# A change to a kernel

A Trainium2 kernel in raw Bass. Each change is traced through the code before it is run; then its result is given, and at the end why.

## The inputs

From the reference program:

~~~python
D_MODEL = 1024
BATCH = 1
SEQ = 256
DEPTH = 2
CHUNK = 64
HEAD_DIM = 64
ROT_DIM = HEAD_DIM // 4
ROPE_THETA = 500000.0
N_HEADS_A = 6
N_HEADS_B = 5
N_HEADS_C = 5
WIDTH_A = N_HEADS_A * HEAD_DIM
WIDTH_B = N_HEADS_B * HEAD_DIM
WIDTH_C = N_HEADS_C * HEAD_DIM
MIX_WIDTH = WIDTH_A + WIDTH_B + WIDTH_C
IDX_HEADS = 8
IDX_DIM = 64
TOPK_MAX = 256
PREV_CHUNKS = 8
BAND = (PREV_CHUNKS + 1) * CHUNK
REL_CLIP = 128
Q_BLOCK = 128
N_BRANCH = 3
FFN_HIDDEN = -(-8 * D_MODEL // (3 * 256)) * 256
RMS_EPS = 1e-6
FORGET_BIAS_LO = 2.0
FORGET_BIAS_HI = 6.0
SPLIT_SIZES = (WIDTH_A, WIDTH_A, WIDTH_A, IDX_HEADS * IDX_DIM, IDX_DIM, IDX_HEADS,
               3 * WIDTH_B, 3 * WIDTH_C, N_HEADS_C, N_BRANCH * D_MODEL)
IN_WIDTH = sum(SPLIT_SIZES)
N_MIXERS = 2
MOBA_HEADS = 16
MOBA_BLOCK = 256
MOBA_TOPK = 3
MOBA_Q_CHUNK = 32
DIL_GROUPS = ((128, 1), (512, 4), (2048, 16))
DIL_HEADS_PER_GROUP = 4
DIL_HEADS = DIL_HEADS_PER_GROUP * len(DIL_GROUPS)
DIL_BLOCK = 128
def setup_inputs(seed=0):
    out = dict(first_inputs(seed))
    for name, value in second_inputs(seed + 1).items():
        if name != "x":
            out[name + "_2"] = value
    return out
def setup_inputs(seed=0):
    import zlib
    import numpy as np
    out = dict(_drawn_inputs(seed))
    spreads = {}
    factors = {'ada_b': 3.32, 'norm1_g': 3.155}
    for name, (base, spread) in spreads.items():
        noise = np.random.default_rng([zlib.crc32(name.encode()), seed]).standard_normal(out[name].shape)
        drawn = base * np.exp(spread * noise) if base else spread * noise
        out[name] = __import__('jax').numpy.asarray(drawn.astype(out[name].dtype))
    for name, factor in factors.items():
        out[name] = (out[name] * factor).astype(out[name].dtype)
    return out
~~~

## The kernel

This version passes the check below. Parts that the changes do not touch are left out, as marked.

~~~python
from contextlib import ExitStack
import numpy as np
import concourse.bass as bass
from concourse import mybir
F32 = mybir.dt.float32
F32R = mybir.dt.float32r
I32 = mybir.dt.int32
ALU = mybir.AluOpType
ACT = mybir.ActivationFunctionType
AX_X = mybir.AxisListType.X
P = 128
S = 256
NT = S // P
D = 1024
KT = D // P
CW = 512
DEPTH = 2
DH = 64
CHUNK = 64
HA, HB, HC, HI = 6, 5, 5, 8
FFN = 2816
DFF = 4096
REL = 128
MOBA_H, DIL_H = 16, 12
DIL = ((128, 1), (512, 4), (2048, 16))
TOPK = S // 4
ALPHA = (2.0 * DEPTH) ** 0.25
RMS_EPS, LN_EPS = 1e-6, 1e-5
SCALE = DH ** -0.5
NEG = -1e30
IDX_OUT = -1e38
PICKED = -3e38
QA, KA, VA = 0, HA * DH, 2 * HA * DH
QI = 3 * HA * DH
KI = QI + HI * DH
WI = KI + DH
QB = WI + HI
QC = QB + HB * DH
KB, KC = QB + 2 * HB * DH, QB + 3 * HB * DH
VB, VC = QB + 4 * HB * DH, QB + 5 * HB * DH
FC = VC + HC * DH
GATE = FC + HC
# ... lines 43 to 62 stand in the diff
NPR, NU = 7, 3
FIRST_BANK = {(0, 2): 0, (0, 0): 1, (0, 3): 0, (0, 1): 1}
ADA_HOME = (("gates",) * 8 + ("mod",) * 2 + ("masks",) * 2, ("masks",) * 6 + ("gates",) * 4 + ("masks",) * 2)
NH = 5
NV = 5
UNIT_K = 2
SPLIT = 4
BRANCHES = ((0, "C"), (1, "C"), (0, "B"), (0, "A"), (1, "B"), (1, "A"))
BRANCH_K = {"A": (0, (0, 1, 2)), "B": (3, (0, 1, 2)), "C": (5, (3, 4, 5))}
BRANCH_TURNS = {21: 0, 23: 1, 24: 2, 25: 3}
def constants():
    p = np.arange(P)[:, None]
    k = np.arange(S)[None, :]
    d = P + p - k
    parts = [("ident", np.eye(P)), ("ones", np.ones((P, P))), ("eps", np.tile(np.array([[RMS_EPS, LN_EPS]]), (P, 1)))]
    rot = DH // 4
    inv = np.float32(500000.0) ** (-np.arange(0, rot, 2, dtype=np.float32) / np.float32(rot))
    parts.append(("inv", np.tile(inv.astype(np.float32)[None], (P, 1))))
    parts += [("causal", np.where(d >= 0, 0.0, NEG))]
    parts += [("band", np.where(k // CHUNK <= (P + p) // CHUNK, 0.0, NEG))]
    parts.append(("tri", np.where(P + p <= np.arange(3 * P)[None, :], 1 / SCALE, 0.0)))
    inv2 = (1.0 / (np.float32(10000.0) ** (np.arange(0, DH, 2, dtype=np.float32) / np.float32(DH)))).astype(np.float32)
    for t in range(NT):
        ang = ((t * P + p).astype(np.float32) * inv2[None]).astype(np.float32).astype(np.float64)
        parts.append((f"cc{t}", np.concatenate([np.cos(ang), np.cos(ang)], 1)))
        parts.append((f"ss{t}", np.concatenate([-np.sin(ang), np.sin(ang)], 1)))
    for g, (window, dil) in enumerate(DIL):
        parts.append((f"dil{g}", np.where((d >= 0) & (d <= window) & (d % dil == 0), 0.0, NEG)))
    at, cols = {}, 0
    for name, a in parts:
        at[name] = (cols, cols + a.shape[1])
        cols += a.shape[1]
    return np.concatenate([a for _, a in parts], 1).astype(np.float32), at
class Signal:
    def __init__(self, sem, name, book):
        self.sem, self.name, self.known, self.new = sem, name, book[0], book[1]
        self.count = 0
    def mark(self, event):
        self.count += 1
        self.new[self.name, event] = self.count
        return 1
    def at(self, event):
        return self.known[self.name, event] if self.known else 1
def plan():
    chunks, stream = [], []
    count = {"w": 0, "ada": 0, "vec": 0}
    pair = [0]
    def chunk(key, src, row0, ktiles, col0, ncols, steps=None):
        c = dict(key=key, kind="gemm", pair=pair[0] % 2, ncols=ncols, units=[])
        pair[0] += 1
        for k0 in range(0, ktiles, UNIT_K):
            n = min(UNIT_K, ktiles - k0)
            u = dict(kind="w", index=count["w"], n=n, ncols=ncols, src=(src, row0 + k0 * P, n, col0, ncols))
            u["tiles"] = [[(k0 + i, i)] for i in range(n)] if steps is None else steps[k0 // UNIT_K]
            count["w"] += 1
            c["units"].append(u)
        chunks.append(c)
        return c
    def vec(name, src, col0, ncols=CW):
        v = dict(kind="vec", index=count["vec"], name=name, src=(src, col0, ncols), ncols=ncols)
        count["vec"] += 1
        return v
    def ada(l, c):
        units = []
        for i in range(KT // UNIT_K):
            units.append(dict(kind="ada", index=count["ada"], l=l, c=c, i=i))
            count["ada"] += 1
        return dict(key=("ada", l, c), kind="ada", units=units, bank=FIRST_BANK.get((l, c), c % 2))
    def norm1_g(l, half):
        return vec(("norm1_g", l, half), ("norm1_g", l), half * CW)
    def ada_vecs(l, c):
        vs = [vec(("ada_b", l, c), ("ada_b", l), c * CW)]
        if c in (2, 3):
            vs.append(norm1_g(l, c - 2))
        if c in (8, 9):
            vs.append(vec(("norm2_g", l, c - 8), ("norm2_g", l), (c - 8) * CW))
        return vs
    def put(c, vec_args=None):
        stream.extend(c["units"][:-1])
        if vec_args:
            stream.append(vec(*vec_args))
        stream.append(c["units"][-1])
    def phase(parts, adas, summed=True, lead=0, tail=0):
        units = [(l, c, n) for l, c in adas for n in range(KT // UNIT_K)]
        made = {}
        total = sum(-(-args[3] // UNIT_K) for _, args in parts) - lead - tail
        seen = sent = 0
        for vec_args, args in parts:
            done = []
            c = chunk(*args)
            for n, u in enumerate(c["units"]):
                if vec_args and n == len(c["units"]) - 1:
                    stream.append(vec(*vec_args))
                stream.append(u)
                seen += 1
                while sent * total < (seen - lead) * len(units) and sent < len(units):
                    l, a, i = units[sent]
                    if i == 0:
                        made[l, a] = ada(l, a)
                    last_ = i == KT // UNIT_K - 1
                    if last_ and summed:
                        stream.extend(ada_vecs(l, a))
                    stream.append(made[l, a]["units"][i])
                    if last_:
                        done.append(made[l, a])
                    sent += 1
            if summed:
                chunks.extend(done)
        return list(made.values())
    scale0, shift0, scale1, shift1 = first = [ada(0, c) for c in (2, 0, 3, 1)]
    chunks.extend(first)
    stream.extend(scale0["units"] + [norm1_g(0, 0)] + shift0["units"])
# ... lines 175 to 182 stand in the diff
            stream.extend(c0["units"][0:2] + scale1["units"] + [norm1_g(0, 1)] + c1["units"][0:1] + shift1["units"][0:2])
            stream.extend(c1["units"][1:2] + shift1["units"][2:4])
            for c, v in ((c0, vec0), (c1, vec1)):
                stream.extend((c["units"][2], vec(*v), c["units"][3]))
            phase(parts[2:], [(l, c) for c in (4, 5, 6, 7)])
        else:
            phase(parts, [(l, c) for c in (6, 7, 8, 9)], lead=6)
        parts = []
        for j in range(N_GATE):
            parts.append(((("b_gate", l, j), ("b_in", l), GATE + j * CW), (("gate", l, j), ("w_in", l), 0, KT, GATE + j * CW, CW)))
        late = phase(parts, [(l, 8), (l, 9)] if l == 0 else [], summed=False)
        for cc, b in BRANCHES:
            k0, at = BRANCH_K[b]
            put(chunk(("branch", l, cc, b), ("w_branch", l), k0 * P, 3, cc * CW, CW,
                      steps=[[[(at[0], 0)], [(at[1], 1)]], [[(at[2], 0)]]]))
        for cc in range(D // CW):
            put(chunk(("wout", l, cc), ("w_out", l), 0, KT, cc * CW, CW))
            if cc == 0:
                for a in late:
                    stream.extend(ada_vecs(*a["key"][1:]))
                chunks.extend(late)
        parts = []
        for j in range(-(-FFN // CW)):
            n = min(CW, FFN - j * CW)
            parts.append((None, (("ffg", l, j), ("w_ffn_in", l), 0, KT, j * CW, n)))
            parts.append((None, (("ffu", l, j), ("w_ffn_in", l), 0, KT, FFN + j * CW, n)))
        if l + 1 < DEPTH:
            parts.append((None, (("ffo", l, 0), ("w_ffn_out", l), 0, FFN // P, 0, CW)))
            phase(parts, [(l, 10), (l, 11)] + [(l + 1, c) for c in range(6)], lead=SPLIT, tail=3)
        else:
            phase(parts, [(l, 10), (l, 11)], lead=SPLIT, tail=8)
        for cc in range(1 if l + 1 < DEPTH else 0, D // CW):
            put(chunk(("ffo", l, cc), ("w_ffn_out", l), 0, FFN // P, cc * CW, CW))
    stream.extend(vec(("final_g", h), ("final_g",), h * CW) for h in range(2))
    for i in range(2):
        heads = (MOBA_H, DIL_H)[i]
        w = 3 * heads * DH
        for j in range(-(-w // CW)):
            n = min(CW, w - j * CW)
            put(chunk(("qkv", i, j), (("moba_w_qkv", "dil_w_qkv")[i],), 0, KT, j * CW, n))
        for cc in range(2):
            put(chunk(("wo", i, cc), (("moba_w_o", "dil_w_o")[i],), 0, heads * DH // P, cc * CW, CW))
        stream.extend(vec((v, i, h), (v, i), h * CW) for h in range(2) for v in ("ln_mix_g", "ln_mix_b"))
        for j in range(DFF // CW):
            put(chunk(("mi", i, j), ("mlp_w_in", i), 0, KT, j * CW, CW))
        for cc in range(2):
            put(chunk(("mo", i, cc), ("mlp_w_out", i), 0, DFF // P, cc * CW, CW))
        stream.extend(vec((v, i, h), (v, i), h * CW) for h in range(2) for v in ("ln_mlp_g", "ln_mlp_b"))
    for n, v in enumerate(v for v in stream if v["kind"] == "vec"):
        v["index"] = n
    for kind in ("ada", "w"):
        for n, u in enumerate(u for u in stream if u["kind"] == kind):
            u["index"] = n
    last = {}
    for c in chunks:
        place = c["pair"] if c["kind"] == "gemm" else ("ada", c["bank"])
        c["before"] = last.get(place)
        last[place] = c["key"]
    return chunks, stream
def heads_one():
    out = [dict(kind="I", h=h, q=QI + h * DH, k=KI) for h in range(HI)]
    out += [dict(kind="B", h=h, q=QB + h * DH, k=KB + h * DH, v=VB + h * DH, o=(HA + h) * DH) for h in range(HB)]
    out += [dict(kind="C", h=h, q=QC + h * DH, k=KC + h * DH, v=VC + h * DH, o=(HA + HB + h) * DH) for h in range(HC)]
    out += [dict(kind="A", h=h, q=QA + h * DH, k=KA + h * DH, v=VA + h * DH, o=h * DH) for h in range(HA)]
    return out
def heads_two(i):
    n = (MOBA_H, DIL_H)[i]
    kind = "MD"[i]
    return [dict(kind=kind, h=h, q=h * DH, k=(n + h) * DH, v=(2 * n + h) * DH, o=h * DH) for h in range(n)]
def build(nc, dram, out, cat, book):
    with ExitStack() as ctx:
        program(nc, ctx, dram, out, cat, book)
def program(nc, ctx, dram, out, cat, book):
    chunks, stream = plan()
    by_key = {c["key"]: c for c in chunks}
    vec_of = {i["name"]: i for i in stream if i["kind"] == "vec"}
    ring = [i for i in stream if i["kind"] != "vec"]
    w_ring = [i for i in ring if i["kind"] == "w"]
    for n, i in enumerate(w_ring):
        i["slot"], i["turn"] = n % NR, n // NR
        i["evicts"] = w_ring[n - NR] if n >= NR else None
    ada_ring = [i for i in ring if i["kind"] == "ada"]
    first_homes = ("rows",) * NPR + ("gates",) * NG + ("upper",) * NU
    def home_of(u):
        n = ada_ring.index(u)
        return first_homes[n] if n < len(first_homes) else ADA_HOME[u["l"]][u["c"]]
    for home, size in (("gates", NG), ("masks", NC), ("mod", 1), ("rows", NPR), ("upper", NU)):
        last_in = {}
        mine = [i for i in ada_ring if home_of(i) == home]
        for n, i in enumerate(mine):
            i["home"], i["slot"], i["turn"] = home, n % size, n // size
            i["evicts"] = last_in.get(n % size)
            last_in[n % size] = i
    plan_at = [-(-nc.sbuf_base // 64) * 64]
    top = []
    def place(name, shape, dt=F32, at=None):
        size = int(np.prod(shape[1:])) * 4
        offset = plan_at[0] if at is None else at
        if at is None:
            plan_at[0] += -(-size // 32) * 32
        top.append(offset + size)
# ... lines 284 to 287 left out
    HT, turned_at = place("turned", [P, KT + 1, 2, S], F32R)
# ... lines 289 to 292 left out
    PROJ, union = place("proj_rows", [P, NT, PROJ_W])
# ... lines 294 to 296 left out
    assert NPR * UNIT_K * CW <= NT * PROJ_W
# ... lines 298 to 300 left out
    one_end = union + max(FFN // P * 2 * S * 4 + 2 * NT * CW * 4, NT * (PROJ_W + 3 * D) * 4)
# ... lines 302 to 306 left out
        t, at = place(name, shape, at=free_at[0])
# ... lines 308 to 346 left out
    COND, CT = small(KT), small(KT)
# ... lines 348 to 352 left out
    SHIFT = ZN[:, 0:KT]
# ... lines 354 to 424 left out
    def freed_by(vec):
# ... lines 426 to 430 left out
        if what in ("ada_b", "b_in", "b_gate"):
            return drained, ({"ada_b": "ada", "b_in": "proj", "b_gate": "gate"}[what], *ix)
# ... lines 433 to 435 left out
    def _(sp):
        sp.dma_start(COND, dram["c"].rearrange("b (p k) -> (b p) k", p=P)).then_inc(c_in, 16)
        sp.dma_start(CON[:, 0:n_early], dram["constants"][:, 0:n_early]).then_inc(const_in, 16)
        for item in stream:
            if item["kind"] == "vec":
                n = item["index"]
                if n >= NV:
                    signal_, event = freed_by(vectors[n - NV])
                    sp.wait_ge(signal_.sem, signal_.at(event))
                (name, *ix), col0, ncols = item["src"]
                a = dram[name]
                row = (a[ix[0]:ix[0] + 1, :] if ix else a.rearrange("(a n) -> a n", a=1))[:, col0:col0 + ncols]
                sp.dma_start(VEC[:, n % NV, 0:ncols], row.to_broadcast([P, ncols])).then_inc(vec_in[n % NV], 16)
                continue
            old = item["evicts"]
            if old is not None and old["kind"] == "w":
                sp.wait_ge(lo_ready.sem, lo_ready.at((old["index"], old["n"] - 1)))
            elif old is not None:
                sp.wait_ge(ada_done_by(old).sem, ada_done_by(old).at(old["index"]))
            if item["kind"] == "ada":
                l, c, i = item["l"], item["c"], item["i"]
                if (l, c, i) == (1, 6, 0):
                    sp.wait_ge(drained.sem, drained.at(("ffo", 0, 1)))
                if (l, c, i) in ((0, 10, 0), (1, 10, 0)):
                    sp.wait_ge(unit_used.sem, unit_used.at(last_unit["branch", l, 1, "B"]))
                if (l, c, i) == (0, 4, 0):
                    sp.dma_start(CON[:, n_early:n_const], dram["constants"][:, n_early:n_const]).then_inc(late_const_in, 16)
                if (l, c, i) == (0, 0, 0):
                    sp.dma_start(X[:, :, :], dram["x"][0].rearrange("(t p) d -> p t d", p=P)).then_inc(x_in, 16)
                src = dram["ada_w"][l].rearrange("(p k) n -> p k n", p=P)[:, i * UNIT_K:(i + 1) * UNIT_K, c * CW:(c + 1) * CW]
                sp.dma_start(ada_raw(item), src).then_inc(ada_in[item["home"]][item["slot"]], 16)
            else:
                src, row0, n, col0, ncols = item["src"]
                a = tile_rows(src)[row0:row0 + n * P, col0:col0 + ncols].rearrange("(k p) n -> p k n", p=P)
                key = item["index"]
                if key == dil_at:
                    sp.wait_ge(masked.sem, masked.at((DEPTH - 1, HI + HB + HC - 1)))
                    a0, b0 = cat["dil0"][0], cat["dil2"][1]
                    sp.dma_start(DILM[:, :, :], dram["constants"][:, a0:b0].rearrange("p (g k) -> p g k", g=3)).then_inc(dil_in, 16)
                sp.dma_start(RAW[:, item["slot"], 0:n, 0:ncols], a).then_inc(raw_in[item["slot"]], 16)
        for t in range(NT):
            if t == 0:
                sp.wait_ge(rows.sem, rows.at(("h", ("end2", 1), 0, 1)))
            else:
                sp.wait_ge(vec_used.sem, vec_used.at(("ln_mlp_b", 1, 1)))
            sp.dma_start(out[0, t * P:(t + 1) * P, :], X[:, t, :]).then_inc(out_in, 16)
        sp.wait_ge(out_in, 16 * NT)
    @block.gpsimd
    def _(pool):
        def gain_rows(half):
            pool.wait_ge(x_in, 16)
            g = vec_ready(pool, ("norm1_g", 0, half))
            cols = slice(half * CW, (half + 1) * CW)
            for t in range(NT):
                ins = pool.tensor_tensor(O[:, t, cols], X[:, t, cols], g, ALU.mult)
            ins.then_inc(gained.sem, gained.mark(half))
        first_gate = by_key["gate", 0, 0]["units"][0]["index"]
        pooled = [i for i in ada_ring if i["home"] == "mod"]
        def modulation_sum(u):
            pool.wait_ge(ada_in["mod"][0], 16 * (u["turn"] + 1))
            total = MOD[:, u["c"] * CW:(u["c"] + 1) * CW]
            for k in range(UNIT_K):
                kt = u["i"] * UNIT_K + k
                part = ada_raw(u)[:, k, :]
                ins = pool.tensor_scalar(part if kt else total, part, COND[:, kt:kt + 1], None, ALU.mult)
                if kt:
                    ins.then_inc(pool_chain.sem, pool_chain.mark(("scaled", u["c"], kt)))
                    pool.wait_ge(pool_chain.sem, pool_chain.at(("scaled", u["c"], kt)))
                    ins = pool.tensor_tensor(total, total, part, ALU.add)
                if k < UNIT_K - 1:
                    ins.then_inc(pool_chain.sem, pool_chain.mark(("added", u["c"], kt)))
                    pool.wait_ge(pool_chain.sem, pool_chain.at(("added", u["c"], kt)))
            ins.then_inc(ada_pooled.sem, ada_pooled.mark(u["index"]))
            pool.wait_ge(ada_pooled.sem, ada_pooled.at(u["index"]))
        pool.memset(FIRST[32:64, CW:2 * CW], 0.0).then_inc(cleared.sem, cleared.mark("shift"))
        pool.memset(FIRST[32:64, 2 * CW:4 * CW], 1.0 / 32).then_inc(cleared.sem, cleared.mark("ones"))
        pool.wait_ge(cleared.sem, cleared.at("ones"))
        gain_rows(0)
        pool.wait_ge(rows.sem, rows.at("cond"))
        for u in (i for i in ring if i["kind"] == "w"):
            s, n, w = u["index"] % NH, u["n"], u["ncols"]
            if u["index"] == 2:
                gain_rows(1)
            pool.wait_ge(hi_ready.sem, hi_ready.at(u["index"]))
# ... lines 520 to 526 stand in the diff
        todo = [c for c in chunks]
        def pair_free(c):
            what, i, *half = c["before"]
            if half == [1] and what in ("wo", "mo") or c["before"] == ("ffo", 1, 1):
                pe.wait_ge(vec_used.sem, vec_used.at(("final_g", 1) if what == "ffo" else ({"wo": "ln_mix_b", "mo": "ln_mlp_b"}[what], i, 1)))
                return
            if c["before"][0] == "mi":
                pe.wait_ge(act_side.sem, act_side.at(("relu", *c["before"][1:])))
            else:
                pe.wait_ge(drained.sem, drained.at(c["before"]))
        def unit(c, i, A, tiles=range(NT), between=None):
            u = c["units"][i]
            if i == 0 and tiles[0] == 0 and c["before"] is not None:
                pair_free(c)
            s, w = u["index"] % NH, u["ncols"]
            nt = [(a, b) for tile in u["tiles"] for a, b in tile]
            for t in tiles:
                for m, (a, b) in enumerate(nt):
                    if m and between:
                        between()
                    if t == tiles[0]:
                        pe.wait_ge(lo_ready.sem, lo_ready.at((u["index"], b)))
                    xs = A[:, a, :, t * P:(t + 1) * P]
                    passes = ((0, HI_), (0, LO), (1, HI_))
                    for q, (part, W) in enumerate(passes):
                        ins = pe.matmul(BANK[2 * c["pair"] + t][:, 0:w], xs[:, part, :], W[:, s, b, 0:w],
                                        start=(i == 0 and m == 0 and q == 0),
                                        stop=(i == len(c["units"]) - 1 and m == len(nt) - 1 and q == 2))
            if tiles[-1] == NT - 1:
                ins.then_inc(unit_used.sem, unit_used.mark(u["index"]))
            elif i == len(c["units"]) - 1:
                ins.then_inc(product.sem, product.mark(("first tile", c["key"])))
        def ending(A, following=None):
            c = todo.pop(0)
            n = len(c["units"])
            for i in range(n - SPLIT):
                unit(c, i, A)
            for t in range(NT):
                for i in range(max(0, n - SPLIT), n):
                    last = following is not None and (t, i) == (NT - 1, n - 1)
                    unit(c, i, A, (t,), (lambda: turn_tile(*following[:2], 0, following[2])) if last else None)
            if following is not None:
                turn_tile(*following[:2], 1, following[2])
        def turn_tile(tag, src, n, ready):
            t, half = n // 2, n % 2
            if n >= 2:
                pe.wait_ge(turned_lo.sem, turned_lo.at((tag, "tile", n - 2)))
            signal_, event = ready(t, half)
            pe.wait_ge(signal_.sem, signal_.at(event))
            for j in range(4):
                ins = pe.transpose(BANK[(TQ, TP)[n % 2]][:, j * P:(j + 1) * P],
                                   src[:, t, (4 * half + j) * P:(4 * half + j + 1) * P], con("ident"))
            ins.then_inc(turned.sem, turned.mark((tag, "tile", n)))
        def beginning(tag, src, ready, A):
            c = todo.pop(0)
            assert len(c["units"]) == SPLIT
            for i in range(SPLIT):
                pe.wait_ge(turned_lo.sem, turned_lo.at((tag, "tile", i // 2)))
                unit(c, i, A, (0,))
                if i >= 2:
                    turn_tile(tag, src, i, ready)
            for i in range(SPLIT):
                pe.wait_ge(turned_lo.sem, turned_lo.at((tag, "tile", 2 + i // 2)))
                unit(c, i, A, (1,))
        def ada_sum(c):
            _, l, n = c["key"]
            if c["before"] is not None and c["before"][1:] not in FIRST_BANK:
                pair_free(c)
            by = ada_done_by(c["units"][-1])
            pe.wait_ge(by.sem, by.at(c["units"][-1]["index"]))
            pe.matmul(BANK[SB_[c["bank"]]][:, :], con("ones"), MOD[:, n * CW:(n + 1) * CW],
                      start=True, stop=True).then_inc(product.sem, product.mark(c["key"]))
        def gemms(A, n=None, until=None):
            while todo and (todo[0]["key"][0] in until or todo[0]["kind"] == "ada"):
                c = todo.pop(0)
                if c["kind"] == "ada":
                    ada_sum(c)
                else:
                    for i in range(len(c["units"])):
                        unit(c, i, A)
        def turn(tag, src, groups, n, ready, ntiles=KT):
# ... lines 608 to 620 left out
        def turn_and_start(tag, src, ready, A, ntiles=KT, turned_before=0, between=None):
# ... lines 622 to 729 left out
        for l in range(DEPTH):
# ... lines 731 to 756 left out
            gemms(HT, until=("proj",))
            heads = heads_one()
            pe.wait_ge(drained.sem, drained.at(("proj", l, N_PROJ - 1)))
# ... lines 760 to 777 left out
            def branch_unit(l, cc, b, u):
                pe.wait_ge(turned_lo.sem, turned_lo.at((("o", l), {"C": (1, 0), "B": (2, 1), "A": (3, 4)}[b][u])))
                unit(by_key["branch", l, cc, b], u, HT if b == "A" else BT)
# ... lines 781 to 795 left out
            while todo[0]["key"][0] in ("gate", "branch"):
# ... lines 797 to 799 left out
            for cc, b in ((0, "B"), (0, "A"), (1, "B")):
                for u in range(2):
                    branch_unit(l, cc, b, u)
            ready = lambda g: (drained, ("branch", l, g // 2, "A"))
# ... lines 804 to 863 left out
    def _(act):
# ... lines 865 to 872 left out
                    act.wait_ge(unit_used.sem, unit_used.at(u["index"] - NH))
                act.activation(HI_[:, s, 0:n, 0:w], RAW[:, u["slot"], 0:n, 0:w], ACT.Copy)\
                    .then_inc(hi_ready.sem, hi_ready.mark(u["index"]))
# ... lines 876 to 878 left out
        def turn_hi(tag, A, ntiles=KT, order=None, part=slice(None)):
# ... lines 880 to 933 left out
        def heads_hi(l, n):
            act.wait_ge(turned.sem, turned.at((("o", l), n)))
            for (A, k, nk, lo, hi), at in turned_parts(n):
                ins = act.activation(A[lo:hi, k:k + nk, 0, :], BANK[TQ][lo:hi, at * S:(at + nk) * S].rearrange("p (k s) -> p k s", k=nk), ACT.Copy)
# ... lines 938 to 1004 left out
        for l in range(DEPTH):
# ... lines 1006 to 1012 left out
            for j in range(N_PROJ):
                prep_chunk(("proj", l, j))
                if j == 3:
                    prep_chunk(("proj", l, j), NH + 2)
# ... lines 1017 to 1042 left out
            for cc, b in BRANCHES[2:]:
                if (cc, b) == (1, "A"):
                    turn_hi(("y", l), AT, part=slice(0, 2))
                prep_chunk(("branch", l, cc, b), 3)
# ... lines 1047 to 1098 left out
    def _(dve):
# ... lines 1100 to 1123 left out
        def ada_upto(n):
            while ada_done[0] < len(ada_units) and ada_units[ada_done[0]][0] < n:
# ... lines 1126 to 1134 left out
                for k in range(UNIT_K):
# ... lines 1136 to 1144 left out
                    total = MOD[:, cols] if kt == KT - 1 else partial
# ... lines 1146 to 1149 left out
        def ada_drain(key):
# ... lines 1151 to 1154 left out
            ada_drained.append(key)
# ... lines 1156 to 1174 left out
        def turn_lo(tag, A, ntiles=KT, order=None, part=slice(None)):
# ... lines 1176 to 1204 left out
        def first_rows(half):
# ... lines 1206 to 1212 left out
            ada_drained.append(scale)
        def first_shift(half):
# ... lines 1215 to 1217 left out
            ada_drained.append(shift)
# ... lines 1219 to 1279 left out
        def attention(tag, heads, mask_of, weave, pipe, outputs, late=None):
# ... lines 1281 to 1291 left out
            for k in range(len(heads) + pipe["weigh"]):
# ... lines 1293 to 1317 left out
                if pipe["turn"] == pipe["weigh"]:
                    copy_turned(k - pipe["turn"])
                    late(k)
# ... lines 1321 to 1324 left out
        def scaled_output(tag):
            def put(h, hd, bank):
                m = 2 * h
                if h % 2 == 0:
                    dve.wait_ge(exped.sem, exped.at((tag, h + 1)))
                    link(v.reciprocal(RR[:, m:m + 4], RS[:, m:m + 4]))
                dve.wait_ge(headed.sem, headed.at((tag, h)))
                tell(v.tensor_tensor(O[:, :, hd["o"]:hd["o"] + DH], bank[:, 384:512].rearrange("p (t d) -> p t d", t=NT),
                                RR[:, m:m + 2].unsqueeze(2).to_broadcast([P, NT, DH]), ALU.mult),
                    head_out, (tag, h))
            return put
# ... lines 1336 to 1373 left out
        for l in range(DEPTH):
# ... lines 1375 to 1405 left out
            for j in range(N_PROJ):
                key = ("proj", l, j)
                if j < N_PROJ - 1:
                    before(key)
                b = vec_ready(dve, ("b_in", l, j))
# ... lines 1411 to 1432 left out
                    link(v.reciprocal(ZA, ZU))
                    link(v.tensor_tensor(ZD, ZD, ZA, ALU.mult))
                else:
                    dve.wait_ge(act_side.sem, act_side.at(("zl", l)))
                    link(v.tensor_tensor(ZL, ZL, ZD, ALU.subtract))
                    say(v.scalar_tensor_tensor(LF, ZN, 0.0, ZL, ALU.max, ALU.add), ("logf", l))
            def mask_of(hd, l=l):
                if hd["kind"] == "B":
                    return MB[:, hd["h"], ::-1], MB[:, hd["h"], 0:P][:, ::-1]
                if hd["kind"] == "C":
                    return CM[:, hd["h"], 0:S], CM[:, hd["h"], S:S + P]
                return IDX[:, 0:S], IDX[:, S:S + P]
            first = by_key[("gate", l, 0)]["units"][0]["index"]
            def heads_lo(n, l=l):
                dve.wait_ge(turned_hi.sem, turned_hi.at((("o", l), n)))
                for (A, k, nk, lo, hi), at in turned_parts(n):
                    ins = v.tensor_tensor(A[lo:hi, k:k + nk, 1, :], BANK[TQ][lo:hi, at * S:(at + nk) * S].rearrange("p (k s) -> p k s", k=nk),
                                          A[lo:hi, k:k + nk, 0, :].bitcast(F32), ALU.subtract)
                tell(ins, turned_lo, (("o", l), n))
            def weave(k, l=l):
                if k - 1 in BRANCH_TURNS:
                    heads_lo(BRANCH_TURNS[k - 1])
                if k == N_HEADS + ONE["turn"] - 1:
                    branch_out(0, "C")
                if k in (1, 2):
                    log_forget(k - 1)
                if k == 3:
                    dve.wait_ge(forget.sem, forget.at((l, "cols")))
                    say(v.tensor_copy(F8, BANK[TP][:, 0:2 * HC]), ("forget cols", l))
                elif 4 <= k < 4 + HC:
                    c = k - 4
                    dve.wait_ge(forget.sem, forget.at((l, c)))
                    v.scalar_tensor_tensor(CM[:, c, 0:S], BANK[TP][:, 0:S], F8[:, HC + c:HC + c + 1], con("causal"), ALU.subtract, ALU.add)
                    say(v.scalar_tensor_tensor(CM[:, c, S:S + P], BANK[TP][:, 0:P], F8[:, c:c + 1], con("causal")[:, P:S], ALU.subtract, ALU.add),
                        ("forget mask", l, c))
                if HI - HB <= k < HI:
                    h = k - (HI - HB)
                    dve.wait_ge(bias_in[h], 16 * (l + 1))
                    link(v.scalar_tensor_tensor(MB[:, h, :], MB[:, h, :], 1 / SCALE, con("band")[:, ::-1], ALU.mult, ALU.add))
            def late(k, l=l):
                if k == HI + HB + HC + ONE["score"]:
                    v.memset(BT[DH:P, 2, :, :].bitcast(F32), 0.0)
                    link(v.memset(BT[0:DH, 3, :, :].bitcast(F32), 0.0))
                u = k
                if u > 0 and u % 4 == 0:
                    key = ("gate", l, u // 4 - 1)
                    b = vec_ready(dve, ("b_gate", l, u // 4 - 1))
                    banks = product_ready(dve, key)
                    j = u // 4 - 1
                    v.tensor_tensor(GATES[:, 0, j * CW:(j + 1) * CW], banks[0][:, :], b, ALU.add)
                    tell(v.tensor_tensor(GATES[:, 1, j * CW:(j + 1) * CW], banks[1][:, :], b, ALU.add), drained, key)
                r = k - (HI + 2)
                if 0 <= r < TOPK // 8:
                    for a, cols in ((0, slice(0, S)), (8, slice(S, S + P))):
                        ins = v.max(MAX8[:, a:a + 8], IDX[:, cols])
                    link(ins)
                    for a, cols in ((0, slice(0, S)), (8, slice(S, S + P))):
                        ins = v.match_replace(IDX[:, cols], MAX8[:, a:a + 8], IDX[:, cols], PICKED)
                    link(ins)
                    if r == TOPK // 8 - 1:
                        link(v.tensor_scalar(IDX[:, :], IDX[:, :], PICKED, NEG, ALU.not_equal, ALU.mult))
            def branch_out(cc, b, l=l):
                n = "ABC".index(b)
                key = ("branch", l, cc, b)
                banks = product_ready(dve, key)
                j = (n * D + cc * CW) // CW
                dve.wait_ge(act_side.sem, act_side.at(("gate", l, j)))
                made = [GATES[:, t, 2 * D + cc * CW:2 * D + (cc + 1) * CW] for t in range(NT)]
                for t in range(NT):
                    g = GATES[:, t, j * CW:(j + 1) * CW]
                    ins = v.scalar_tensor_tensor(made[t] if b == "C" else banks[t][:, :], g, 1.0, banks[t][:, :], ALU.add, ALU.mult)
                if b == "C":
                    tell(ins, drained, key)
                    return
                link(ins)
                for t in range(NT):
                    ins = v.tensor_tensor(made[t], made[t], banks[t][:, :], ALU.add)
                tell(ins, drained, key)
            attention(l, heads_one(), mask_of, weave, ONE, scaled_output(l), late)
            heads_lo(4)
# ... lines 1513 to 1520 stand in the diff
                cc = key[-1]
                before(key)
                banks = product_ready(dve, key)
                for t in range(NT):
                    ins = v.scalar_tensor_tensor(banks[t][:, :], banks[t][:, :], factor, MOD[:, gain + cc * CW:gain + (cc + 1) * CW], ALU.mult, ALU.mult)
                link(ins)
                for t in range(NT):
                    xs = X[:, t, cc * CW:(cc + 1) * CW]
                    ins = v.tensor_tensor(banks[t][:, :] if coef is None else xs, xs, banks[t][:, :], ALU.add)
                tell(ins, drained, key)
                after(key)
                if coef is not None:
                    scaled(cc, coef, to=banks)
            add_to_x(("wout", l, 0), 2 * D, 0.5, 4 * D)
            across_rms(("wout", l, 1), 2 * D, 0.5, ("n2", l), 4 * D, 3 * D, ("n2", l))
            n_ff = -(-FFN // CW)
            for j in range(n_ff):
                n = min(CW, FFN - j * CW)
                kg, ku = ("ffg", l, j), ("ffu", l, j)
                before(kg)
                banks = product_ready(dve, kg)
                dve.wait_ge(act_side.sem, act_side.at(("tg", l, j)))
                for t in range(NT):
                    ins = v.scalar_tensor_tensor(TG[:, j % 2, t, 0:n], TG[:, j % 2, t, 0:n], 1.0, banks[t][:, 0:n], ALU.add, ALU.mult)
                tell(ins, drained, kg)
                after(kg)
                if j:
                    turn_lo_ffn(("a", l), j - 1, CW // P)
                before(ku)
                banks = product_ready(dve, ku)
                for t in range(NT):
                    ins = v.scalar_tensor_tensor(O[:, t, (j % 2) * CW:(j % 2) * CW + n], TG[:, j % 2, t, 0:n], 0.5, banks[t][:, 0:n], ALU.mult, ALU.mult)
                tell(ins, drained, ku)
                after(ku)
            turn_lo_ffn(("a", l), n_ff - 1, (FFN - (n_ff - 1) * CW) // P)
            more = l + 1 < DEPTH
            following = ("n1", l + 1) if more else "final"
            add_to_x(("ffo", l, 0), 5 * D, 1.0, D if more else None)
            across_rms(("ffo", l, 1), 5 * D, 1.0, following, D if more else None, 0,
                       following if more else ("x", 0))
        stats = STAT.rearrange("p (t c s) -> p t c s", t=NT, c=2)
        def residual(key):
            banks = product_ready(dve, key)
            for t in range(NT):
                ins = v.scalar_tensor_tensor(banks[t][:, :], X[:, t, 0:CW], ALPHA, banks[t][:, :], ALU.mult, ALU.add)
            link(ins)
            for t in range(NT):
                ins = v.bn_stats(stats[:, t, 0, :], banks[t][:, :])
            tell(ins, drained, key)
        def across_ln(key, tag, names, next_tag):
            g_name, b_name, i = names
            def take(t, step):
                if step == 0:
                    bank = tile_ready(dve, key, t)
                    link(v.scalar_tensor_tensor(bank[:, :], X[:, t, CW:2 * CW], ALPHA, bank[:, :], ALU.mult, ALU.add))
                else:
                    link(v.bn_stats(stats[:, t, 1, :], pair_banks(key)[t][:, :]))
            def norm(t):
                say(v.bn_aggr(MV[:, 2 * t:2 * t + 2], STAT[:, 12 * t:12 * t + 12]), ("var", (tag, t)))
                reciprocal_root(tag, t)
                for half in range(2):
                    xs = X[:, t, half * CW:(half + 1) * CW]
                    bank = pair_banks(key if half else (*key[:2], 0))[t][:, :]
                    g = vec_ready(dve, (g_name, i, half))
                    ins = v.scalar_tensor_tensor(bank, bank, MV[:, 2 * t:2 * t + 1], g, ALU.subtract, ALU.mult)
                    if t:
                        vec_free((g_name, i, half), ins)
                    else:
                        link(ins)
                    b = vec_ready(dve, (b_name, i, half))
                    ins = v.scalar_tensor_tensor(xs, bank, RR[:, t:t + 1], b, ALU.mult, ALU.add)
                    if t:
                        vec_free((b_name, i, half), ins)
                    else:
                        say(ins, ("h", tag, 0, half))
            across_norm(take, norm, next_tag)
        for i in range(2):
            heads = heads_two(i)
            nh = len(heads)
            w = 3 * nh * DH
            for j in range(-(-w // CW)):
# ... lines 1602 to 1605 left out
                for t in range(NT):
                    if rot:
# ... lines 1608 to 1612 left out
                        link(v.tensor_tensor(four(px), four(px), wide(f"cc{t}"), ALU.mult))
# ... lines 1614 to 1684 left out
_INS = ["x", "c", "positions", "ada_w", "ada_b", "norm1_g", "w_in", "b_in", "rel_bias", "w_branch", "w_out",
# ... lines 1686 to 1705 left out
~~~

## The check

Each version is built for the chip and then run in the instruction-level simulator with its race detector on. The run must end, and the outputs must be finite and agree with the reference within bounds. A version can fail by a data race, a semaphore race, a deadlock, NaN or inf, wrong values, a read of memory that it has not written, or a refusal by the build. The simulator fills memory that was never written with NaN and refuses most reads of bytes that still belong to an earlier tile.

## Change 1, to the kernel above

~~~diff
--- before.py
+++ after.py
@@ -43,20 +43,21 @@
 PROJ_W = GATE + 1
 IN_W = GATE + 3 * D
 N_PROJ = -(-PROJ_W // CW)
+PW = -(-PROJ_W // N_PROJ)
 N_GATE = 3 * D // CW
 PROJ_SRC = (0, QB, QB + 5 * DH, QB + 10 * DH, QB + 15 * DH, QB + 20 * DH, QB + 25 * DH, FC, PROJ_W)
 PROJ_DST = (0, QB, KB, VB, QC, KC, VC, FC)
 def proj_pieces(j):
     out = []
     for a, b, d in zip(PROJ_SRC, PROJ_SRC[1:], PROJ_DST):
-        lo, hi = max(a, j * CW), min(b, (j + 1) * CW)
+        lo, hi = max(a, j * PW), min(b, (j + 1) * PW)
         if lo >= hi:
             continue
         d += lo - a
         if out and out[-1][1] + out[-1][2] == d:
             out[-1][2] += hi - lo
         else:
-            out.append([lo - j * CW, d, hi - lo])
+            out.append([lo - j * PW, d, hi - lo])
     return out
 NR = 5
 NG, NC = 6, 3
@@ -175,8 +176,8 @@
     for l in range(DEPTH):
         parts = []
         for j in range(N_PROJ):
-            n = min(CW, PROJ_W - j * CW)
-            parts.append(((("b_in", l, j), ("b_in", l), j * CW, n), (("proj", l, j), ("w_in", l), 0, KT, j * CW, n)))
+            n = min(PW, PROJ_W - j * PW)
+            parts.append(((("b_in", l, j), ("b_in", l), j * PW, n), (("proj", l, j), ("w_in", l), 0, KT, j * PW, n)))
         if l == 0:
             (vec0, args0), (vec1, args1) = parts[:2]
             c0, c1 = chunk(*args0), chunk(*args1)
@@ -520,7 +521,7 @@
             for b in range(n):
                 pool.tensor_tensor(LO[:, s, b, 0:w], RAW[:, u["slot"], b, 0:w], HI_[:, s, b, 0:w].bitcast(F32),
                                    ALU.subtract).then_inc(lo_ready.sem, lo_ready.mark((u["index"], b)))
-            if u["index"] >= first_gate - 2 and (u["index"] - first_gate + 2) % 3 == 0 and pooled:
+            if u["index"] >= first_gate - 2 and (u["index"] - first_gate + 2) % 4 == 0 and pooled:
                 modulation_sum(pooled.pop(0))
     @block.tensor
     def _(pe):
@@ -1513,8 +1514,8 @@
             branch_out(1, "C")
             branch_out(0, "B")
             branch_out(0, "A")
+            branch_out(1, "B")
             turn_lo(("y", l), AT, part=slice(0, 2))
-            branch_out(1, "B")
             branch_out(1, "A")
             turn_lo(("y", l), AT, part=slice(2, 4))
             def add_to_x(key, gain, factor, coef):
~~~

### Trace

1. Hunks in order.
   - Constants: `PW = -(-PROJ_W // N_PROJ)` is new, and `proj_pieces` cuts by PW. This touches PROJ columns.
   - `plan`: the `("proj", l, j)` chunks and `b_in` rows take start j*PW and width n. This touches RAW, HI_, LO, VEC and the product banks.
   - Pool loop: the period of `modulation_sum` goes from 3 to 4 units. This touches MOD, the one "mod" raw slot, `ada_in["mod"][0]` and `ada_pooled`.
   - DVE: `branch_out(1, "B")` moves ahead of `turn_lo(("y", l), AT, part=slice(0, 2))`. This touches GATES, product banks and AT.

2. Projection widths. QI = 1152, KI = 1664, WI = 1728, QB = 1736, QC = 2056, KB = 2376, KC = 2696, VB = 3016, VC = 3336, FC = 3656, GATE = 3661, PROJ_W = 3662. N_PROJ = 8, so PW = 458. Chunk 0 covers 0..458, chunk 3 covers 1374..1832, and chunk 7 covers 3206..3662 with n = 456. Old widths were seven of 512 and one of 78. The new ranges tile 0..3662 with no gap, and 458 fits a 512-word bank.

3. Pieces. For j = 3, lo = 1374 up to QB = 1736 gives [0, 1374, 362]; the next source range starts at 1736 with destination QB and merges to width 458. For j = 7 the sources run from 3206 and the offset subtracts 7*458, matching the DMA column. Source and destination agree. The drain that consumes the pieces is partly left out, so its dependence on j cannot be read; nothing printed contradicts the new cut.

4. "rows" home. Does an earlier drain overwrite raw ada data in PROJ? `first_homes` puts only the first seven ada units there, belonging to (0,2) and (0,0), and ADA_HOME never names "rows". Their sums feed the scale and shift behind the first projection operand, so the width change does not move that order.

5. DVE move. Could `branch_out(1, "B")` need the y turn? The PE issues `for cc, b in ((0, "B"), (0, "A"), (1, "B"))` before `ready = lambda g: (drained, ("branch", l, g // 2, "A"))` is formed. The product of (1,B) therefore does not depend on the y turn, and (0,A) is still drained before both moved calls. No circle from this hunk.

6. Pool period: which units are pooled? ADA_HOME[0] gives "mod" to c = 8 and 9, layer 1 gives none, so `pooled` holds 8 units, k = 0..7. The home has size 1, so unit k evicts unit k-1.

7. Where the stream puts them. `late = phase(parts, [(l, 8), (l, 9)] ..., summed=False)` has 6 gate chunks of 4 units: total = 24, len(units) = 8, lead = 0. The test is sent*24 < seen*8. Seen = 1 sends k = 0; seen = 4 sends k = 1; seen = 22 sends k = 7 (168 < 176, while at seen = 21, 168 < 168 is false). With fg = `first_gate`, ada unit k follows weight unit fg+3k; unit 7 lies between fg+21 and fg+22.

8. When Pool consumes them. The condition is now (index - fg + 2) % 4 == 0, so unit k is summed after the low part of weight fg-2+4k: k = 0 at fg-2, k = 3 at fg+10, k = 6 at fg+22, k = 7 at fg+26. Under period 3, k = 6 was summed at fg+16.

9. First and middle trips. For k = 0, Pool at fg-2 waits on `ada_in["mod"][0]`, whose DMA follows weight fg; that weight's slot needs low parts of fg-5 (NR = 5), already made. For k = 3, SP stands behind fg+9 and needs unit 2, summed at fg+6: available. For k = 6, SP stands behind fg+18 and needs unit 5, summed at fg+18: just available.

10. Last trip, k = 7. SP has issued weights through fg+21, then waits in `sp.wait_ge(ada_done_by(old).sem, ada_done_by(old).at(old["index"]))` for unit 6. The body of `ada_done_by` is left out, but the only printed computation on a "mod" unit is `modulation_sum`, which marks `ada_pooled`. Unit 6 is summed only after Pool passes `pool.wait_ge(hi_ready.sem, hi_ready.at(u["index"]))` for fg+22. That mark comes from the ACT copy of RAW for fg+22, whose DMA stands behind the blocked wait on SP's in-order stream. SP waits for Pool, Pool for ACT, ACT for SP. No other queue loads that weight, so the circle is closed on every schedule.

11. Weighing. The width change and the DVE move show no printed fault. The period of 4 outruns a stream spaced at 3 by one unit at the eighth pooled unit, with only one raw slot. The forecast is a deadlock in layer 0's gate phase: SP before ada unit 7, Pool at weight fg+22.

Verdict before the run: it deadlocks (chance of passing: 3 in 100).

### Result

The version deadlocked.

~~~text
DeadlockException: Deadlock detected!
simulate(): machine quiescent with 11 timeline(s) still parked — deadlock:
  Core 0: PL waits for ACT, ACT waits for SP, SP waits for PL.
  Core 0: PL is stuck at I-1595 (TensorTensor, kernel.py:522): hi_ready (Sem145) is 54 and must be >= 55. ACT I-11820 (Activation, kernel.py:875) would add 1, but comes 1 instruction after I-11819, where ACT is stuck; 423 more instructions would add to it.
  Core 0: ACT is stuck at I-11819 (EventSemaphore, just before kernel.py:875): raw_in4 (Sem104) is 160 and must be >= 176. SP I-292 (DMACopy, kernel.py:476) would add 16, but comes 1 instruction after I-290, where SP is stuck; 84 more instructions would add to it.
  Core 0: SP is stuck at I-290 (DMACopy, kernel.py:467): ada_pooled (Sem149) is 6 and must be >= 7. PL I-1604 (TensorTensor, kernel.py:505) would add 1, but comes 5 instructions after I-1595, where PL is stuck; 1 more instruction would add to it.
  Core 0: DVE is stuck at I-14483 (EventSemaphore, just before kernel.py:1316): scored (Sem160) is
~~~

## Trying a fix

Step 10 found this circle. With `first_gate` 32, PL lacks `hi_ready` 55 for weight 54 (fg+22); ACT lacks `raw_in4` 176, turn 10 of slot 4; SP, before pooled unit 7, lacks `ada_pooled` 7, unit 6's mark. The period `% 4` set it off, so the stream's spacing of 3 must return.

~~~diff
--- before.py
+++ after.py
@@ -522,5 +522,5 @@
                 pool.tensor_tensor(LO[:, s, b, 0:w], RAW[:, u["slot"], b, 0:w], HI_[:, s, b, 0:w].bitcast(F32),
                                    ALU.subtract).then_inc(lo_ready.sem, lo_ready.mark((u["index"], b)))
-            if u["index"] >= first_gate - 2 and (u["index"] - first_gate + 2) % 4 == 0 and pooled:
+            if u["index"] >= first_gate - 2 and (u["index"] - first_gate + 2) % 3 == 0 and pooled:
                 modulation_sum(pooled.pop(0))
     @block.tensor
~~~

Unit k is summed after weight fg-2+3k, so unit 6 is summed at fg+16, ahead of SP's wait behind fg+21, and unit 7 at fg+19. Its own load, behind fg+21, needs the low part of fg+16 and unit 6's sum, which are already made. The 458-column cut and the moved `branch_out(1, "B")` stay. The remaining risk is a left-out drain or rotation line tied to the old projection columns, or a later fault that the deadlock hid; both look unlikely. Chance of passing: 85 in 100.

The patched version passed the check.

The run confirms that period 3 removes the circle (the patched version was not run on a chip). It cures the fault and gives up the change's period of 4. "must return" in the cause is false: Pool's period had changed, not the stream's spacing, and another mend is open. Period 4 with both tests of the condition counted from `first_gate - 3` sums unit 6 at fg+21, by count just in time; no run tested it. The remark on the drain and rotation lines guessed at left-out code.

## Why change 1 failed

The deciding rule comes from the code: a one-slot ring filled by an in-order stream needs its old occupant consumed without any item that the stream loads after the next occupant. Before the change Pool's period equalled the stream's spacing. Unit k-1 was summed after weight fg+3k-5, and unit k is loaded behind weight fg+3k, so the margin was the same for every unit.

A chip would hang as well, since each engine runs its own instruction stream and the three waits are ordinary semaphore waits; not run there.

The trace in hindsight. The forecast was right. Step 10 decided it, on the placements of steps 7 and 8.

Step 10 rested on the left-out body of `ada_done_by`; the message settles it by naming `ada_pooled` as SP's wait. Step 3 left the projection drain open, and step 5's "No circle" did not go through the partly printed ACT order. The word "outruns" in step 11 is misleading: with a period of 4 Pool falls behind the stream. The patched version keeps the 458-column cut and the moved `branch_out(1, "B")` and passes, so neither is a fault under this check.

To carry over. When the rate at which an engine consumes a one-slot buffer is changed, tabulate for every item, the last above all, its place in the loading stream against the place where its predecessor is consumed. The predecessor's consumption must not need anything that the same in-order stream loads after the item that replaces it.
